# Handshake that lets the weight stream refill the ring after the layer-0 recurrence has used the ring as score storage

A Trainium2 kernel in raw Bass, reviewed for correctness before it was run.

## The reference

~~~python
import math
import jax, jax.numpy as jnp
from jax import lax
import numpy as np
D_MODEL = 1024
BATCH = 1
SEQ = 512
DEPTH = 2
GDN_HEADS = 4
GDN_DK = 128
GDN_DV = 128
GDN_CONV = 4
GDN_CHUNK = 64
RWKV_HEADS = 8
RWKV_N = 64
RWKV_DECAY_LORA = 64
RWKV_AAA_LORA = 64
RWKV_GATE_LORA = 128
RWKV_LN_EPS = 64e-5
NSA_HEADS = 16
NSA_GROUPS = 2
NSA_HD = 64
CMP_LEN = 32
CMP_STRIDE = 16
CMP_HIDDEN = 256
SEL_BLOCK = 64
SEL_TOPN = 16
WINDOW = 512
NSA_QBLOCK = 64
ROPE_THETA = 500000.0
ROPE_DIM = NSA_HD // 4
D_FF = 4 * D_MODEL
NORM_EPS = 1e-6
GDN_QK_W = GDN_HEADS * GDN_DK
GDN_V_W = GDN_HEADS * GDN_DV
GDN_CONV_W = 2 * GDN_QK_W + GDN_V_W
GDN_W = GDN_CONV_W + GDN_V_W + 2 * GDN_HEADS
RWKV_W = RWKV_HEADS * RWKV_N
RWKV_IN_W = 3 * RWKV_W + RWKV_DECAY_LORA + RWKV_AAA_LORA + RWKV_GATE_LORA
AB_IN_W = GDN_W + RWKV_IN_W
AB_OUT_W = GDN_V_W + RWKV_W
NSA_KV_W = NSA_GROUPS * NSA_HD
NSA_IN_W = NSA_HEADS * NSA_HD + 6 * NSA_KV_W + 3 * NSA_HEADS
NSA_OUT_W = NSA_HEADS * NSA_HD
N_EVEN = (DEPTH + 1) // 2
N_ODD = DEPTH // 2
kernel_name = 'hybrid_gdn_rwkv7_nsa_trunk'
def rmsnorm(x, w):
    x32 = x.astype(jnp.float32)
    y = x32 * lax.rsqrt(jnp.mean(x32 * x32, axis=-1, keepdims=True) + NORM_EPS)
    return (y * w.astype(jnp.float32)).astype(x.dtype)
def l2norm(x):
    return x * lax.rsqrt(jnp.sum(x * x, axis=-1, keepdims=True) + 1e-6)
def partial_rotary(x, pos):
    half = ROPE_DIM // 2
    inv_freq = ROPE_THETA ** (-jnp.arange(half, dtype=jnp.float32) * (2.0 / ROPE_DIM))
    ang = pos.astype(jnp.float32)[:, None, :, None] * inv_freq
    cos = jnp.cos(ang).astype(x.dtype)
    sin = jnp.sin(ang).astype(x.dtype)
    x1, x2, rest = x[..., :half], x[..., half:ROPE_DIM], x[..., ROPE_DIM:]
    return jnp.concatenate([x1 * cos - x2 * sin, x2 * cos + x1 * sin, rest], axis=-1)
def masked_softmax(s, mask):
    s = jnp.where(mask, s.astype(jnp.float32), -jnp.inf)
    m = jnp.max(s, axis=-1, keepdims=True)
    m = jnp.where(jnp.isfinite(m), m, 0.0)
    e = jnp.where(mask, jnp.exp(s - m), 0.0)
    return e / jnp.maximum(jnp.sum(e, axis=-1, keepdims=True), 1e-30)
def causal_dwconv(x, w):
    return lax.conv_general_dilated(
        x, w[:, None, :].astype(x.dtype), window_strides=(1,),
        padding=[(w.shape[0] - 1, 0)], dimension_numbers=('NWC', 'WIO', 'NWC'),
        feature_group_count=x.shape[-1])
def gated_delta_chunked(q, k, v, beta, g):
    B_, H_, T_, dk = q.shape
    dv = v.shape[-1]
    C = GDN_CHUNK
    NC = T_ // C
    q = q.reshape(B_, H_, NC, C, dk)
    k = k.reshape(B_, H_, NC, C, dk)
    v = v.reshape(B_, H_, NC, C, dv)
    beta = beta.reshape(B_, H_, NC, C)
    gc = jnp.cumsum(g.reshape(B_, H_, NC, C), axis=-1)
    tril = jnp.tril(jnp.ones((C, C), bool))
    strict = jnp.tril(jnp.ones((C, C), bool), -1)
    decay = jnp.exp(jnp.where(tril, gc[..., :, None] - gc[..., None, :], -jnp.inf))
    a_mat = jnp.where(strict, beta[..., :, None] * jnp.einsum('bhncd,bhned->bhnce', k, k) * decay, 0.0)
    rhs = jnp.concatenate([v * beta[..., None], k * (beta * jnp.exp(gc))[..., None]], axis=-1)
    sol = lax.linalg.triangular_solve(a_mat + jnp.eye(C, dtype=a_mat.dtype), rhs,
                                      left_side=True, lower=True, unit_diagonal=True)
    u, w = sol[..., :dv], sol[..., dv:]
    intra = jnp.where(tril, jnp.einsum('bhncd,bhned->bhnce', q, k) * decay, 0.0)
    q_g = q * jnp.exp(gc)[..., None]
    k_g = k * jnp.exp(gc[..., -1:] - gc)[..., None]
    g_last = jnp.exp(gc[..., -1])
    def step(S, inp):
        u_n, w_n, q_n, k_n, a_n, gl = inp
        v_new = u_n - jnp.einsum('bhcd,bhdv->bhcv', w_n, S)
        o = jnp.einsum('bhcd,bhdv->bhcv', q_n, S) + jnp.einsum('bhce,bhev->bhcv', a_n, v_new)
        S = S * gl[..., None, None] + jnp.einsum('bhcd,bhcv->bhdv', k_n, v_new)
        return S, o
    xs = tuple(jnp.moveaxis(t, 2, 0) for t in (u, w, q_g, k_g, intra, g_last))
    S0 = jnp.zeros((B_, H_, dk, dv), jnp.float32)
    _, o = lax.scan(step, S0, xs)
    return jnp.moveaxis(o, 0, 2).reshape(B_, H_, T_, dv)
def gdn_mixer(f, conv_w, a_log, dt_bias, norm_w):
    B_, T_, _ = f.shape
    qkv = jax.nn.silu(causal_dwconv(f[..., :GDN_CONV_W], conv_w))
    q = qkv[..., :GDN_QK_W]
    k = qkv[..., GDN_QK_W:2 * GDN_QK_W]
    v = qkv[..., 2 * GDN_QK_W:]
    z = f[..., GDN_CONV_W:GDN_CONV_W + GDN_V_W]
    b = f[..., GDN_CONV_W + GDN_V_W:GDN_CONV_W + GDN_V_W + GDN_HEADS]
    a = f[..., GDN_CONV_W + GDN_V_W + GDN_HEADS:]
    def heads(t, d):
        return t.reshape(B_, T_, GDN_HEADS, d).transpose(0, 2, 1, 3)
    q = l2norm(heads(q, GDN_DK)) * GDN_DK ** -0.5
    k = l2norm(heads(k, GDN_DK))
    v = heads(v, GDN_DV)
    beta = jax.nn.sigmoid(b).transpose(0, 2, 1)
    g = (-jnp.exp(a_log) * jax.nn.softplus(a + dt_bias)).transpose(0, 2, 1)
    o = gated_delta_chunked(q, k, v, beta, g).transpose(0, 2, 1, 3)
    o = rmsnorm(o, norm_w) * jax.nn.silu(z.reshape(B_, T_, GDN_HEADS, GDN_DV))
    return o.reshape(B_, T_, GDN_V_W)
def rwkv7_mixer(f, mu, w0, w2, a0, a2, g2, k_k, k_a, r_k, ln_w, ln_b):
    B_, T_, _ = f.shape
    f_prev = jnp.concatenate([jnp.zeros_like(f[:, :1]), f[:, :-1]], axis=1)
    f = f + (f_prev - f) * mu
    W = RWKV_W
    r, k, v = f[..., :W], f[..., W:2 * W], f[..., 2 * W:3 * W]
    o0 = 3 * W
    wd = f[..., o0:o0 + RWKV_DECAY_LORA]
    ad = f[..., o0 + RWKV_DECAY_LORA:o0 + RWKV_DECAY_LORA + RWKV_AAA_LORA]
    gd = f[..., o0 + RWKV_DECAY_LORA + RWKV_AAA_LORA:]
    w_log = -jax.nn.softplus(-(w0 + jnp.tanh(wd) @ w2)) - 0.5
    decay = jnp.exp(-jnp.exp(w_log))
    a = jax.nn.sigmoid(a0 + ad @ a2)
    g = jax.nn.sigmoid(gd) @ g2
    def heads(t):
        return t.reshape(B_, T_, RWKV_HEADS, RWKV_N)
    kk = l2norm(heads(k * k_k))
    k = k * (1.0 + (a - 1.0) * k_a)
    r_h, k_h, v_h, w_h, a_h = heads(r), heads(k), heads(v), heads(decay), heads(a)
    def step(S, inp):
        r_t, w_t, k_t, v_t, kk_t, a_t = inp
        sa = jnp.einsum('bhvk,bhk->bhv', S, -kk_t)
        S = (S * w_t[:, :, None, :] + sa[..., None] * (kk_t * a_t)[:, :, None, :]
             + v_t[..., None] * k_t[:, :, None, :])
        return S, jnp.einsum('bhvk,bhk->bhv', S, r_t)
    xs = tuple(jnp.moveaxis(t, 1, 0) for t in (r_h, w_h, k_h, v_h, kk, a_h))
    S0 = jnp.zeros((B_, RWKV_HEADS, RWKV_N, RWKV_N), jnp.float32)
    _, y = lax.scan(step, S0, xs)
    y = jnp.moveaxis(y, 0, 1)
    mean = jnp.mean(y, axis=-1, keepdims=True)
    var = jnp.mean(jnp.square(y - mean), axis=-1, keepdims=True)
    y = ((y - mean) * lax.rsqrt(var + RWKV_LN_EPS)).reshape(B_, T_, W) * ln_w + ln_b
    bonus = jnp.sum(r_h * k_h * r_k, axis=-1, keepdims=True) * v_h
    return (y + bonus.reshape(B_, T_, W)) * g
def compress_blocks(t, pe, w1, w2):
    B_, G_, T_, d = t.shape
    c = t.reshape(B_, G_, T_ // CMP_STRIDE, CMP_STRIDE, d)
    blocks = jnp.concatenate([c[:, :, :-1], c[:, :, 1:]], axis=3) + pe
    h = jax.nn.silu(blocks.reshape(B_, G_, -1, CMP_LEN * d) @ w1)
    return h @ w2
def nsa_mixer(f, pos, pe_k, w1_k, w2_k, pe_v, w1_v, w2_v):
    B_, T_, _ = f.shape
    H, G, D = NSA_HEADS, NSA_GROUPS, NSA_HD
    HPG = H // G
    QW, KV = H * D, G * D
    q = f[..., :QW].reshape(B_, T_, H, D).transpose(0, 2, 1, 3)
    k_c, v_c, k_s, v_s, k_w, v_w = [
        f[..., QW + i * KV:QW + (i + 1) * KV].reshape(B_, T_, G, D).transpose(0, 2, 1, 3)
        for i in range(6)]
    gates = jax.nn.sigmoid(f[..., QW + 6 * KV:]).reshape(B_, T_, H, 3).transpose(0, 2, 1, 3)
    q = partial_rotary(q, pos) * D ** -0.5
    k_s = partial_rotary(k_s, pos)
    k_w = partial_rotary(k_w, pos)
    n_cmp = T_ // CMP_STRIDE - 1
    kc = partial_rotary(compress_blocks(k_c, pe_k, w1_k, w2_k), pos[:, CMP_LEN - 1::CMP_STRIDE])
    vc = compress_blocks(v_c, pe_v, w1_v, w2_v)
    n_sel = T_ // SEL_BLOCK
    n_top = min(SEL_TOPN, n_sel)
    ks_blk = k_s.reshape(B_, G, n_sel, SEL_BLOCK, D)
    vs_blk = v_s.reshape(B_, G, n_sel, SEL_BLOCK, D)
    pad = ((0, 0), (0, 0), (WINDOW, 0), (0, 0))
    kw_pad = jnp.pad(k_w, pad)
    vw_pad = jnp.pad(v_w, pad)
    c_start = jnp.arange(n_cmp) * CMP_STRIDE
    s_start = jnp.arange(n_sel) * SEL_BLOCK
    overlap = jnp.clip(jnp.minimum(c_start[:, None] + CMP_LEN, s_start[None, :] + SEL_BLOCK)
                       - jnp.maximum(c_start[:, None], s_start[None, :]), 0, None).astype(jnp.float32) / CMP_LEN
    cmp_end = c_start + CMP_LEN - 1
    sel_id = jnp.arange(n_sel)
    bi = jnp.arange(B_)[:, None, None, None]
    gi = jnp.arange(G)[None, :, None, None]
    def q_block(i):
        s = i * NSA_QBLOCK
        t = s + jnp.arange(NSA_QBLOCK)
        qb = lax.dynamic_slice_in_dim(q, s, NSA_QBLOCK, axis=2).reshape(B_, G, HPG, NSA_QBLOCK, D)
        sc = jnp.einsum('bghqd,bgnd->bghqn', qb, kc, preferred_element_type=jnp.float32)
        p_c = masked_softmax(sc, cmp_end[None, :] <= t[:, None])
        o_c = jnp.einsum('bghqn,bgnd->bghqd', p_c, vc)
        imp = jnp.einsum('bghqn,nj->bgqj', p_c, overlap)
        cur = t[:, None] // SEL_BLOCK
        valid = sel_id[None, :] <= cur
        forced = (sel_id[None, :] == 0) | (sel_id[None, :] == cur) | (sel_id[None, :] == cur - 1)
        score = jnp.where(valid, jnp.where(forced, jnp.inf, imp), -jnp.inf)
        _, idx = lax.top_k(score, n_top)
        ksel = ks_blk[bi, gi, idx].reshape(B_, G, NSA_QBLOCK, n_top * SEL_BLOCK, D)
        vsel = vs_blk[bi, gi, idx].reshape(B_, G, NSA_QBLOCK, n_top * SEL_BLOCK, D)
        kpos = (idx[..., None] * SEL_BLOCK + jnp.arange(SEL_BLOCK)).reshape(B_, G, NSA_QBLOCK, -1)
        ss = jnp.einsum('bghqd,bgqkd->bghqk', qb, ksel, preferred_element_type=jnp.float32)
        p_s = masked_softmax(ss, (kpos <= t[:, None])[:, :, None])
        o_s = jnp.einsum('bghqk,bgqkd->bghqd', p_s, vsel)
        kwb = lax.dynamic_slice_in_dim(kw_pad, s, WINDOW + NSA_QBLOCK, axis=2)
        vwb = lax.dynamic_slice_in_dim(vw_pad, s, WINDOW + NSA_QBLOCK, axis=2)
        kp = s - WINDOW + jnp.arange(WINDOW + NSA_QBLOCK)
        wmask = (kp[None, :] >= 0) & (kp[None, :] <= t[:, None]) & (kp[None, :] > t[:, None] - WINDOW)
        sw = jnp.einsum('bghqd,bgkd->bghqk', qb, kwb, preferred_element_type=jnp.float32)
        p_w = masked_softmax(sw, wmask)
        o_w = jnp.einsum('bghqk,bgkd->bghqd', p_w, vwb)
        gb = lax.dynamic_slice_in_dim(gates, s, NSA_QBLOCK, axis=2).reshape(B_, G, HPG, NSA_QBLOCK, 3)
        o = gb[..., 0:1] * o_c + gb[..., 1:2] * o_s + gb[..., 2:3] * o_w
        return o.reshape(B_, H, NSA_QBLOCK, D)
    o = lax.map(q_block, jnp.arange(T_ // NSA_QBLOCK))
    return o.transpose(1, 0, 3, 2, 4).reshape(B_, T_, H * D)
def setup_inputs(seed: int = 0) -> dict:
    key = jax.random.key(seed)
    keys = iter(jax.random.split(key, 40))
    def nrm(shape, scale):
        return jax.random.normal(next(keys), shape, jnp.float32) * scale
    def gain(shape):
        return 1.0 + 0.05 * jax.random.normal(next(keys), shape, jnp.float32)
    def unif(shape, lo, hi):
        return jax.random.uniform(next(keys), shape, jnp.float32, lo, hi)
    E, O = N_EVEN, N_ODD
    x = nrm((BATCH, SEQ, D_MODEL), 1.0)
    positions = (jax.random.randint(next(keys), (BATCH, 1), 0, 1024, dtype=jnp.int32)
                 + jnp.arange(SEQ, dtype=jnp.int32)[None, :])
    dt = jnp.exp(unif((E, GDN_HEADS), math.log(1e-3), math.log(1e-1)))
    return {
        'x': x,
        'positions': positions,
        'norm_mix_pre': gain((DEPTH, D_MODEL)),
        'norm_mix_post': gain((DEPTH, D_MODEL)),
        'norm_ffn_pre': gain((DEPTH, D_MODEL)),
        'norm_ffn_post': gain((DEPTH, D_MODEL)),
        'w_ffn_up': nrm((DEPTH, D_MODEL, D_FF), D_MODEL ** -0.5),
        'w_ffn_down': nrm((DEPTH, D_FF, D_MODEL), D_FF ** -0.5),
        'ab_w_in': nrm((E, D_MODEL, AB_IN_W), D_MODEL ** -0.5),
        'ab_w_out': nrm((E, AB_OUT_W, D_MODEL), AB_OUT_W ** -0.5),
        'gdn_conv': nrm((E, GDN_CONV, GDN_CONV_W), GDN_CONV ** -0.5),
        'gdn_a_log': jnp.log(unif((E, GDN_HEADS), 1.0, 16.0)),
        'gdn_dt_bias': dt + jnp.log(-jnp.expm1(-dt)),
        'gdn_norm': gain((E, GDN_DV)),
        'rwkv_mu': unif((E, RWKV_IN_W), 0.0, 1.0),
        'rwkv_w0': unif((E, RWKV_W), -6.0, -1.0),
        'rwkv_w2': nrm((E, RWKV_DECAY_LORA, RWKV_W), 0.5 * RWKV_DECAY_LORA ** -0.5),
        'rwkv_a0': nrm((E, RWKV_W), 0.1),
        'rwkv_a2': nrm((E, RWKV_AAA_LORA, RWKV_W), 0.5 * RWKV_AAA_LORA ** -0.5),
        'rwkv_g2': nrm((E, RWKV_GATE_LORA, RWKV_W), RWKV_GATE_LORA ** -0.5),
        'rwkv_k_k': 0.85 + nrm((E, RWKV_W), 0.05),
        'rwkv_k_a': gain((E, RWKV_W)),
        'rwkv_r_k': nrm((E, RWKV_HEADS, RWKV_N), 0.1),
        'rwkv_ln_w': gain((E, RWKV_W)),
        'rwkv_ln_b': nrm((E, RWKV_W), 0.01),
        'nsa_w_in': nrm((O, D_MODEL, NSA_IN_W), D_MODEL ** -0.5),
        'nsa_w_out': nrm((O, NSA_OUT_W, D_MODEL), NSA_OUT_W ** -0.5),
        'nsa_pe_k': nrm((O, CMP_LEN, NSA_HD), 0.1),
        'nsa_w1_k': nrm((O, CMP_LEN * NSA_HD, CMP_HIDDEN), (CMP_LEN * NSA_HD) ** -0.5),
        'nsa_w2_k': nrm((O, CMP_HIDDEN, NSA_HD), CMP_HIDDEN ** -0.5),
        'nsa_pe_v': nrm((O, CMP_LEN, NSA_HD), 0.1),
        'nsa_w1_v': nrm((O, CMP_LEN * NSA_HD, CMP_HIDDEN), (CMP_LEN * NSA_HD) ** -0.5),
        'nsa_w2_v': nrm((O, CMP_HIDDEN, NSA_HD), CMP_HIDDEN ** -0.5),
    }
def reference(x, positions, norm_mix_pre, norm_mix_post, norm_ffn_pre, norm_ffn_post,
              w_ffn_up, w_ffn_down, ab_w_in, ab_w_out, gdn_conv, gdn_a_log, gdn_dt_bias,
              gdn_norm, rwkv_mu, rwkv_w0, rwkv_w2, rwkv_a0, rwkv_a2, rwkv_g2, rwkv_k_k,
              rwkv_k_a, rwkv_r_k, rwkv_ln_w, rwkv_ln_b, nsa_w_in, nsa_w_out, nsa_pe_k,
              nsa_w1_k, nsa_w2_k, nsa_pe_v, nsa_w1_v, nsa_w2_v):
    h = x
    for layer in range(DEPTH):
        u = rmsnorm(h, norm_mix_pre[layer])
        j = layer // 2
        if layer % 2 == 0:
            f = (u @ ab_w_in[j]).astype(jnp.float32)
            o_a = gdn_mixer(f[..., :GDN_W], gdn_conv[j], gdn_a_log[j], gdn_dt_bias[j], gdn_norm[j])
            o_b = rwkv7_mixer(f[..., GDN_W:], rwkv_mu[j], rwkv_w0[j], rwkv_w2[j], rwkv_a0[j],
                              rwkv_a2[j], rwkv_g2[j], rwkv_k_k[j], rwkv_k_a[j], rwkv_r_k[j],
                              rwkv_ln_w[j], rwkv_ln_b[j])
            mix = jnp.concatenate([o_a, o_b], axis=-1).astype(h.dtype) @ ab_w_out[j]
        else:
            f = u @ nsa_w_in[j]
            o_c = nsa_mixer(f, positions, nsa_pe_k[j], nsa_w1_k[j], nsa_w2_k[j],
                            nsa_pe_v[j], nsa_w1_v[j], nsa_w2_v[j])
            mix = o_c.astype(h.dtype) @ nsa_w_out[j]
        h = h + rmsnorm(mix, norm_mix_post[layer])
        u = rmsnorm(h, norm_ffn_pre[layer])
        ff = jnp.square(jax.nn.relu(u @ w_ffn_up[layer])) @ w_ffn_down[layer]
        h = h + rmsnorm(ff, norm_ffn_post[layer])
    return h
_drawn_inputs = setup_inputs
def setup_inputs(seed=0):
    import zlib
    import numpy as np
    out = dict(_drawn_inputs(seed))
    spreads = {}
    factors = {'rwkv_w2': 4.991, 'rwkv_a0': 2.697, 'rwkv_k_k': 2.682, 'rwkv_ln_b': 7.624, 'nsa_pe_k': 8.0}
    for name, (base, spread) in spreads.items():
        noise = np.random.default_rng([zlib.crc32(name.encode()), seed]).standard_normal(out[name].shape)
        drawn = base * np.exp(spread * noise) if base else spread * noise
        out[name] = __import__('jax').numpy.asarray(drawn.astype(out[name].dtype))
    for name, factor in factors.items():
        out[name] = (out[name] * factor).astype(out[name].dtype)
    return out
~~~

## The kernel before

This version failed with a data race:

~~~text
RaceCondition: Single-core race (core 0)
WRITE(ring) without proper synchronization with prior op READ(ring) which is PE instruction #1804, but this WRITE is only synchronized with PE instructions through #1798. The current op is SDMA packets on HWDGE queue of SP (qSPDynamicHW) engines 0,1,2,3,4,5,6,7,8,9,10,11,12,13,14,15 (#35 on engine 0).
Prior Instruction I-2629 :  PE Matmult out=[dt.float32@bank5_set:[[512, 128], [1, 64]]] in=[dt.float32@Ub_set:[[512, 128], [1, 64]], dt.float32@ring_set+128:[[4096, 128], [1, 128]]] start_tensor_calc=False stop_tensor_calc=False tile_size=(128, 128) tile_position=(0, 0) 
Current Instruction I-123 :  SP DMACopy out=[dt.float32@ring_set:[[4096, 128], [1, 1024]], R64[SP_bcreg0_lo:SP_bcreg0_hi]] in=[dt.float32@in_wstream_dram_set:R[SP_tmp_121][[1024, 128], [1, 1024]], R64[SP_bcreg0_lo:SP_bcreg0_hi]] queue=qSPDynamicHW mode=Copy oob_is_err=True cce_op=AluOpType.bypass single_packet=False ant_dge_precooked=True  update:S[w_loaded0]+=16
~~~

Parts that the change does not touch are left out, as marked.

~~~python
from contextlib import ExitStack
import numpy as np
import concourse.bass as bass
from concourse import mybir
F32 = mybir.dt.float32
F32R = mybir.dt.float32r
I32 = mybir.dt.int32
ALU = mybir.AluOpType
ACT = mybir.ActivationFunctionType
AX = mybir.AxisListType
P = 128
T = 512
NT = T // P
D = 1024
KD = D // P
FF = 4096
NF = FF // P
RING = 4
GH, RH = 4, 8
RP = RH // 2
PAD = 4
EPS = 1e-6
LN_EPS = 64e-5
QH, KG, HD = 16, 2, 64
HPG = QH // KG
NCMP = 32
HALF = 8
LEVELS = 7
# ... lines 29 to 33 left out
C_CMP = 120
C_OUT1 = 128
C_MLP1 = 136
N_CHUNK = 200
# ... lines 38 to 43 left out
CONST_PARTS = [("ident", P), ("ones", P), ("strict", P), ("incl", P), ("bones", P), ("cum", 2 * P),
               ("pairs", P), ("same", (LEVELS - 1) * P), ("row", 31), ("rows2", 32), ("neg", P), ("cmask", NT * NCMP), ("cneg", NT * NCMP),
               ("ifreq", HALF), ("hsel", 4), ("eps", 4)]
C_OFF, C_N = columns(CONST_PARTS)
PAR_PARTS = [("conv", 48), ("gnorm", 1), ("mu", 14),
             ("k_k", 4), ("k_a", 4), ("r_k", 4), ("a0", 4), ("pe_k", 16), ("pe_v", 16),
             ("w2a2", 512), ("g2", 512), ("w2k", 128), ("w2v", 128), ("alog", 4), ("dtb", 4), ("w0", 512)]
P_OFF, P_N = columns(PAR_PARTS)
# ... lines 52 to 97 left out
def program(nc, wstream, x, pos, params, consts, rows, out):
    with ExitStack() as ctx:
        sems = {}
        def sem(name):
            if name not in sems:
                sems[name] = ctx.enter_context(nc.semaphore(name))
            return sems[name]
        def sb(name, shape, dt=F32, c=ctx):
            return c.enter_context(nc.sbuf_tensor(name, shape, dt))
        bank = [ctx.enter_context(nc.psum_tensor(f"bank{i}", [P, 512], F32)) for i in range(8)]
# ... lines 108 to 111 left out
        rowbuf = sb("rowbuf", [P, D])
        spare = sb("spare", [P, 1])
        spare_act = sb("spare_act", [P, 1])
        st = sb("st", [P, 32])
        def C(name):
            return con[:, C_OFF[name][0]:C_OFF[name][1]]
        def PR(name):
            return par[:, P_OFF[name][0]:P_OFF[name][1]]
        ident, ones, incl, bones = C("ident"), C("ones"), C("incl"), C("bones")
        eps = C("eps")[:, 0:1]
        ln_eps = C("eps")[:, 1:2]
        x_d = x.rearrange("(i p) d -> p i d", p=P)
        out_d = out.rearrange("(i p) d -> p i d", p=P)
        def dense(c, tag):
            return [sb(f"{n}{tag}", [P, k, w], F32R, c=c) for n, k, w in
                    (("uh", KD, T), ("ul", KD, T), ("wh", RING, D), ("wl", RING, D))]
        l0 = ExitStack()
        fT = sb("fT", [P, 26, PAD + T], c=l0)
        z = sb("z", [P, NT, 512], c=l0)
        lws = sb("lws", [P, NT, 512], c=l0)
        gst = sb("gst", [P, 4, 16], c=l0)
        gs = sb("gs", [P, NT, 7, GH], c=l0)
        QB, KB, VB, RB, KRB, VRB, WA, GD = 0, 4, 8, 12, 16, 20, 24, 25
        bonus = sb("bonus", [P, NT, RH], c=l0)
        l0p = ExitStack()
        D0 = dense(l0p, "0")
        utok0 = sb("utok0", [P, 2, D], c=l0p)
        baT = sb("baT", [2 * GH, T], c=l0p)
        tmpc = sb("tmpc", [P, 2, T], c=l0p)
        tmpd = sb("tmpd", [P, 2, T], c=l0p)
        l0p.close()
        kkT = sb("kkT", [P, 4, T], c=l0)
        aT = sb("aT", [P, 4, T], c=l0)
        l0s = ExitStack()
        sq = sb("sq", [P, 2, T], c=l0s)
        nr = sb("nr", [16, T], c=l0s)
        spread = sb("spread", [P, 12, P], c=l0s)
        rk = sb("rk", [P, 4, T], c=l0s)
        l0s.close()
        l0t = ExitStack()
        exq = sb("exq", [P, RP, 2 * P], c=l0t)
        exn = sb("exn", [P, RP, P], c=l0t)
        est = sb("est", [P, NT, 2, RP], c=l0t)
        e12 = sb("e12", [P, RP], c=l0t)
        RA = sb("RA", [P, 2, RP, 2, P], c=l0t)
        Xb = sb("Xb", [P, 6, P], c=l0t)
        U = sb("U", [P, 6, P], c=l0t)
        Ti = sb("Ti", [P, 6, 2, P], c=l0t)
        TT = sb("TT", [P, 12, P], c=l0t)
        gB = sb("gB", [P, GH, P], c=l0t)
        Dn = sb("Dn", [P, 2, GH, P], c=l0t)
        Ds = sb("Ds", [P, 2, GH, P], c=l0t)
        S = sb("S", [P, GH, P], c=l0t)
        Sr = sb("Sr", [P, RP, P], c=l0t)
        VN = sb("VN", [P, GH, P], c=l0t)
        Wb = sb("Wb", [P, 512], c=l0t)
        Ub = sb("Ub", [P, 512], c=l0t)
        Ac = sb("Ac", [P, 2, 6, P], c=l0t)
        Tc = sb("Tc", [P, 6, P], c=l0t)
        SC = [x[:, :, :].rearrange("p a (b c) -> p (a b) c", b=2) for x in (xres, ring)]
        l0t.close()
        l0m = ExitStack()
        o_n = sb("o_n", [P, NT, 512], c=l0m)
        y_n = sb("y_n", [P, NT, 512], c=l0m)
        t1 = sb("t1", [P, NT, 512], c=l0m)
        t2 = kkT
        hst = sb("hst", [P, 8, NT, RH], c=l0m)
        l0m.close()
        l0.close()
        ml = ExitStack()
        HF = NF // 2
        mh = ExitStack()
        hh = sb("hh", [P, HF, T], F32R, c=mh)
        hl = sb("hl", [P, HF, T], F32R, c=mh)
        mh.close()
        utok = sb("utok", [P, 2, D], c=ml)
        sb("rest", [P, 2 * HF * T - 2 * D], c=ml)
        wh_m, wl_m = (sb(n, [P, RING, D], F32R, c=ml) for n in ("wh_m", "wl_m"))
        ffo = sb("ffo", [P, NT, D], c=ml)
        prerow = sb("prerow", [P, D], c=ml)
        uh_m, ul_m = (sb(n, [P, KD, T], F32R, c=ml) for n in ("uh_m", "ul_m"))
        DM = [uh_m, ul_m, wh_m, wl_m]
        hraw = sb("hraw", [P, 2, T], c=ml)
        ml.close()
        def meet(eng, n):
            eng.drain().then_inc(sem("stage_done"), 1)
            eng.wait_ge(sem("stage_done"), 4 * n)
        slot_sems = [sem(f"w_loaded{s}") for s in range(RING)]
        def slot(c):
            return ring[:, c % RING, :]
        def stream(sp):
            for c in range(RING):
                sp.dma_start(slot(c), wstream[c]).then_inc(slot_sems[c], 16)
            first = C_OUT0 // RING - 1
            def refill(it, c, base):
                sp.wait_ge(sem("w_lo"), it * RING + (base + c + 1))
                sp.dma_start(slot(c), wstream[bass.ds(it * RING + (base + RING + c), 1)].rearrange("a p d -> (a p) d")).then_inc(slot_sems[c], 16)
            with sp.Fori(0, first) as it:
                for c in range(RING):
                    refill(it, c, 0)
            sp.wait_ge(sem("scores_read"), 1)
            with sp.Fori(0, N_CHUNK // RING - 1 - first) as it:
                for c in range(RING):
                    refill(it, c, first * RING)
        def split_hi(a, dn, c, it=0, per=0):
            a.e.wait_ge(slot_sems[c % RING], it * (16 * per // RING) + 16 * (c // RING + 1))
            a.e.wait_ge(sem("w_used"), it * per + c + 1)
            a.sig(a.e.activation(dn[2][:, c % RING, :], slot(c), ACT.Copy), sem("w_hi"), it * per + c + 1)
        def used(eng, c, it=0, per=0):
            eng.wait_ge(sem("w_used"), it * per + (c + 1 + RING))
        def split_lo(v, dn, c, it=0, per=0):
            v.e.wait_ge(sem("w_hi"), it * per + c + 1)
            v.sig(v.e.tensor_tensor(dn[3][:, c % RING, :], slot(c), dn[2][:, c % RING, :].bitcast(F32), ALU.subtract), sem("w_lo"), it * per + c + 1)
        def weights(pe, c, it=0, per=0):
            pe.wait_ge(sem("w_lo"), it * per + c + 1)
        def mm3(pe, out, lh, ll, rh, rl, start, stop):
            pe.matmul(out, lh, rh, start=start, stop=False)
            pe.matmul(out, lh, rl, start=False, stop=False)
            return pe.matmul(out, ll, rh, start=False, stop=stop)
        NORM_TURN = (0, 2, 3, 5)
        def norm_pe(pe, c, ut):
            if c == 2:
                pe.wait_ge(sem("right_out"), 12)
            elif c % 2:
                pe.wait_ge(sem("ffo_left"), 4 * (c // 2) + 4)
                pe.wait_ge(sem("ffo_right"), 4 * (c // 2) + 4)
            for i in range(NT):
                pe.wait_ge(sem("norm_u"), 4 * c + i + 1)
                for k in range(KD):
                    ins = pe.transpose(bank[2 * i + k // 4][:, (k % 4) * P:(k % 4 + 1) * P],
                                       ut[:, i % 2, k * P:(k + 1) * P], ident)
                ins.then_inc(sem("turned"), 1)
        def turned(dn, i, h):
            v = (slice(None), slice(4 * h, 4 * h + 4), slice(i * P, (i + 1) * P))
            return dn[0][v], dn[1][v], bank[2 * i + h][:, :].rearrange("p (k t) -> p k t", k=4)
        def norm_act(a, c, dn, ut):
            def high(i):
                a.e.wait_ge(sem("turned"), 4 * NORM_TURN[c] + i + 1)
                for h in range(2):
                    hi, _, src = turned(dn, i, h)
                    a.sig(a.e.activation(hi, src, ACT.Copy), sem("high_done"), 8 * NORM_TURN[c] + 2 * i + h + 1)
            for i in range(NT):
                if c > 0:
                    a.e.wait_ge(sem("x_updated"), 4 * (c - 1) + i + 1)
                if i >= 2:
                    a.e.wait_ge(sem("turned"), 4 * NORM_TURN[c] + i - 1)
                a.link(a.e.activation(ut[:, i % 2, :], xres[:, i, :], ACT.Square, accum_out=st[:, i:i + 1]))
                a.sig(a.e.activation(st[:, 4 + i:5 + i], st[:, i:i + 1], ACT.Sqrt, bias=eps, scale=1.0 / D),
                      sem("norm_root"), 4 * c + i + 1)
                if i >= 1:
                    high(i - 1)
            high(NT - 1)
        def norm_dve(v, c, dn, ut, row):
            def low(i):
                for h in range(2):
                    hi, lo, src = turned(dn, i, h)
                    v.e.wait_ge(sem("high_done"), 8 * NORM_TURN[c] + 2 * i + h + 1)
                    v.link(v.e.tensor_tensor(lo, src, hi.bitcast(F32), ALU.subtract))
            v.e.wait_ge(sem("pre_loaded"), 16 * (c + 1))
            for i in range(NT):
                v.e.wait_ge(sem("norm_root"), 4 * c + i + 1)
                v.link(v.e.reciprocal(st[:, 8 + i:9 + i], st[:, 4 + i:5 + i]))
                v.sig(v.e.scalar_tensor_tensor(ut[:, i % 2, :], xres[:, i, :], st[:, 8 + i:9 + i], row[:, :], ALU.mult, ALU.mult),
                      sem("norm_u"), 4 * c + i + 1)
                if i >= 1:
                    low(i - 1)
            low(NT - 1)
        def pre_in(act, c, row):
            act.dma_start(row[:, :], rows[5 + c:6 + c, :].to_broadcast([P, D])).then_inc(sem("pre_loaded"), 16)
        def post_act(a, c, ready, scratch):
            for i in range(NT):
                ready(i)
                if i >= 2:
                    a.e.wait_ge(sem("post_root"), 4 * c + i - 1)
                a.link(a.e.activation(scratch(i), ffo[:, i, :], ACT.Square, accum_out=st[:, 16 + i:17 + i]))
                a.sig(a.e.activation(st[:, 20 + i:21 + i], st[:, 16 + i:17 + i], ACT.Sqrt, bias=eps, scale=1.0 / D),
                      sem("post_root"), 4 * c + i + 1)
        def post_dve(v, c, ready):
            v.e.wait_ge(sem("row_loaded"), 16 * (c + 1))
            ready(0)
            for i in range(NT):
                if i + 1 < NT:
                    ready(i + 1)
                v.e.wait_ge(sem("post_root"), 4 * c + i + 1)
                v.link(v.e.reciprocal(st[:, 24 + i:25 + i], st[:, 20 + i:21 + i]))
                v.link(v.e.scalar_tensor_tensor(ffo[:, i, :], ffo[:, i, :], st[:, 24 + i:25 + i], rowbuf[:, :],
                                                ALU.mult, ALU.mult))
                v.sig(v.e.tensor_tensor(xres[:, i, :], xres[:, i, :], ffo[:, i, :], ALU.add),
                      sem("x_updated"), 4 * c + i + 1)
        N_LOOP, BODY, NTB = 3, 8, 27
        def F(b):
            return fT[:, b, PAD:]
        def blk_of(it, s, lo=PAD, n=T):
            b = it * 4 + (s if s < 4 else 8 + s)
            return fT[:, bass.ds(b, 1), lo:lo + n].rearrange("p a t -> p (a t)")
        def proj0_pe(pe):
            uh, ul, wh, wl = D0
            def blk(c, b, it, per, wait):
                weights(pe, c, it, per)
                pe.wait_ge(sem("fT_even" if b % 2 == 0 else "fT_odd"), wait)
                for k in range(KD):
# ... lines 313 to 335 left out
            for c in (N_IN0,):
                pass_over(pe, c)
                pe.sem_inc(sem("w_used"), 1)
        def pass_over(pe, c):
            pe.wait_ge(slot_sems[c % RING], 16 * (c // RING + 1))
            pe.wait_ge(sem("w_lo"), c)
            for nm in ("w_hi", "w_lo"):
                pe.sem_inc(sem(nm), 1)
        def proj0_dve(v):
            v.e.sem_inc(sem("fT_even"), 4)
            v.e.sem_inc(sem("shifted"), 2)
            def conv(it, s):
                if s % 2 == 1:
# ... lines 349 to 393 left out
        def proj0_pool(g):
            g.e.sem_inc(sem("diff"), 1)
            with g.e.Fori(0, N_LOOP) as it:
                for s in range(4, BODY):
# ... lines 398 to 407 left out
        def proj0_act(a):
            a.e.sem_inc(sem("fT_odd"), 4)
            a.e.sem_inc(sem("silu"), 2)
            with a.e.Fori(0, N_LOOP) as it:
                for s in range(BODY):
# ... lines 413 to 435 left out
        def elem0_dve(v):
# ... lines 437 to 460 left out
            v.e.wait_ge(sem("gate_a"), 1)
            sp = gst[:, 2, :].rearrange("p (i h) -> p i h", i=NT)
            g3 = gst[:, 3, 0:4].unsqueeze(1).to_broadcast([P, NT, GH])
            v.link(v.e.tensor_tensor(sp, sp, g3, ALU.mult))
            v.sig(v.e.tensor_scalar(gs[:, :, 0, :], sp, -1.0, None, ALU.mult), sem("g_done"), 1)
            v.link(v.e.tensor_copy(gs[:, :, 3, :], gst[:, 0, :].rearrange("p (i h) -> p i h", i=NT)))
            v.link(v.e.tensor_scalar(gs[:, :, 6, :], gst[:, 0, :].rearrange("p (i h) -> p i h", i=NT), -1.0, None, ALU.mult))
# ... lines 468 to 547 left out
        T_PER, X_PER = 3 * LEVELS, 3 * (LEVELS - 1)
        SCORE_BANKS = (5, 6, 7, 5, 6, 7, 5, 6)
        U_BANKS = (3, 4, 3)
# ... lines 551 to 582 left out
        def chunk_pe(pe):
# ... lines 584 to 638 left out
                turn(7, lambda q: aT[:, q, tok(n)])
            def turn_kt(n):
                pe.wait_ge(sem("sc_sb"), RH * n + 7)
                turn(5, lambda q: fT[:, KRB + q, tcol(n)])
            def turn_vr(n):
                pe.wait_ge(sem("sc_sb"), RH * n + 8)
                turn(6, lambda q: fT[:, VRB + q, tcol(n)])
            def turn_a(n):
                for g in range(3):
                    if g == 0:
                        pe.wait_ge(sem("qk_masked"), 2 * n + 2)
                    else:
                        pe.wait_ge(sem("sc_sb"), RH * n + 4 * g)
                    if n:
                        pe.wait_ge(sem("tt_sb"), 3 * (n - 1) + g + 1)
                    for q in range(4):
                        ins = pe.transpose(bank[g][:, q * P:(q + 1) * P], A_of(n, 2 * g + q // 2)[:, q % 2, :], ident)
                    ins.then_inc(sem("a_turned"), 1)
            def level_x(n, lv):
                for g in range(3):
                    at = X_PER * n + 3 * (lv - 1) + g + 1
                    pe.wait_ge(sem("ac_in"), at)
                    pe.wait_ge(sem("t_sb"), T_PER * n + 3 * (lv - 1) + g + 1)
                    for q in range(2):
                        pr = 2 * g + q
                        ins = pe.matmul(as_half(bank[g][:, q * P:(q + 1) * P], lv), Ac[:, lv % 2, pr, :], half_of(Ti[:, pr], lv, 0),
                                        start=True, stop=True)
                    ins.then_inc(sem("x_ready"), 1)
                for g in range(3):
                    pe.wait_ge(sem("tc_sb"), X_PER * n + 3 * (lv - 1) + g + 1)
                    if lv == 1 and n and g < 2:
                        pe.wait_ge(sem("o_done" if g else "s_done"), n)
                    if g == 2:
                        pe.wait_ge(sem("u_sb"), X_PER * n + 3 * (lv - 1) + 1)
                    for q in range(2):
                        ins = pe.transpose(bank[U_BANKS[g]][:, q * P:(q + 1) * P], Tc[:, 2 * g + q, :], ident)
                    ins.then_inc(sem("u_turned"), 1)
            def level_y(n, lv):
                for g in range(3):
                    at = X_PER * n + 3 * (lv - 1) + g + 1
                    pe.wait_ge(sem("x_sb"), at)
                    pe.wait_ge(sem("u_sb"), at)
                    for q in range(2):
                        pr = 2 * g + q
                        ins = pe.matmul(bank[g][:, q * P:(q + 1) * P], U[:, pr, :], Xb[:, pr, :], start=True, stop=True)
                    ins.then_inc(sem("y_ready"), 1)
            def turn_t(n):
                for g in range(3):
                    pe.wait_ge(sem("t_sb"), T_PER * n + X_PER + g + 1)
                    for q in range(4):
                        ins = pe.transpose(bank[g][:, q * P:(q + 1) * P], Ti[:, 2 * g + q // 2, q % 2, :], ident)
                    ins.then_inc(sem("tt_turned"), 1)
            def recur(m):
                last = m == NT - 1
                hv = lambda x, p, h: x[:, VRB + p, PAD + m * P + 64 * (h % 2):PAD + m * P + 64 * (h % 2) + 64]
                pe.wait_ge(sem("vrt_sb"), min(m + 2, NT))
                if m:
                    pe.wait_ge(sem("s_done"), m)
                    for h in range(GH):
                        ins = pe.matmul(bank[3][:, h * P:(h + 1) * P], fT[:, KB + h, tcol(m)], S[:, h, :], start=True, stop=True)
                    ins.then_inc(sem("ks_ready"), 1)
                    for h in range(GH):
                        ins = pe.matmul(bank[4][:, h * P:(h + 1) * P], fT[:, QB + h, tcol(m)], S[:, h, :], start=True, stop=True)
                    ins.then_inc(sem("o1_ready"), 1)
                    pe.wait_ge(sem("state_done"), m)
                for p in range(RP):
                    if m:
                        pe.matmul(bank[5][:, p * P:(p + 1) * P], RA[:, m % 2, p, 0, :], Sr[:, p, :], start=True, stop=False)
                    for h in (2 * p, 2 * p + 1):
                        ins = pe.matmul(bank[5][:, 64 * h:64 * h + 64], SC[m % 2][:, h, 256:384], hv(fT, p, h), start=not m, stop=not m or h % 2 == 1)
                ins.then_inc(sem("w_ready"), 1)
                pe.wait_ge(sem("tt_sb"), 3 * m + 1)
                if m:
                    pe.wait_ge(sem("vv_done"), m)
                for h in range(GH):
                    ins = pe.matmul(bank[6][:, h * P:(h + 1) * P], TT[:, h, :], fT[:, VB + h, tcol(m)], start=True, stop=True)
                ins.then_inc(sem("vn_ready"), 1)
                pe.wait_ge(sem("tt_sb"), 3 * m + 3)
                pe.wait_ge(sem("w_sb"), m + 1)
                for h in range(RH):
                    ins = pe.matmul(bank[7][:, 64 * h:64 * h + 64], TT[:, 4 + h, :], Wb[:, 64 * h:64 * h + 64], start=True, stop=True)
                ins.then_inc(sem("ur_ready"), 1)
                pe.wait_ge(sem("vn_sb"), m + 1)
                if not last:
                    for h in range(GH):
                        ins = pe.matmul(bank[3][:, h * P:(h + 1) * P], lws[:, m, h * P:(h + 1) * P], VN[:, h, :], start=True, stop=True)
                    ins.then_inc(sem("s_ready"), 1)
                if m:
                    pe.wait_ge(sem("o1_sb"), m)
                for h in range(GH):
                    ins = pe.matmul(bank[4][:, h * P:(h + 1) * P], Dn[:, m % 2, h, :], VN[:, h, :], start=True, stop=True)
                ins.then_inc(sem("o2_ready"), 1)
                pe.wait_ge(sem("ub_sb"), m + 1)
                for p in range(RP):
                    if m:
                        pe.matmul(bank[5][:, p * P:(p + 1) * P], RA[:, m % 2, p, 1, :], Sr[:, p, :], start=True, stop=False)
                    for h in (2 * p, 2 * p + 1):
                        pe.matmul(bank[5][:, 64 * h:64 * h + 64], SC[m % 2][:, h, 128:256], Ub[:, 64 * h:64 * h + 64], start=not m, stop=False)
                        ins = pe.matmul(bank[5][:, 64 * h:64 * h + 64], SC[m % 2][:, h, 384:512], hv(fT, p, h), start=False, stop=not m or h % 2 == 1)
                ins.then_inc(sem("yr_ready"), 1)
                if last:
                    pe.sem_inc(sem("scores_read"), 1)
                if not last:
                    for h in range(RH):
                        p, r = h // 2, slice(64 * (h % 2), 64 * (h % 2) + 64)
                        dst = bank[6][r, 64 * p:64 * p + 64]
                        pe.matmul(dst, aT[:, p, m * P + r.start:m * P + r.stop], Ub[:, 64 * h:64 * h + 64], start=True, stop=False)
                        ins = pe.matmul(dst, fT[:, KRB + p, PAD + m * P + r.start:PAD + m * P + r.stop], hv(fT, p, h), start=False, stop=True)
                    ins.then_inc(sem("p_ready"), 1)
            pe.wait_ge(sem("state_init"), 1)
            gates(0)
            cumulate(0)
            turn_v(0)
            turn_k(0)
            products(0)
            for p in range(RP):
                scores(0, p)
            turn_nb(0)
            turn_kt(0)
            turn_vr(0)
            for k in range(NT):
                ahead = k + 1 < NT
                turn_a(k)
                if k:
                    recur(k - 1)
                level_x(k, 1)
                if ahead:
                    gates(k + 1)
                    cumulate(k + 1)
                level_y(k, 1)
                if ahead:
                    turn_v(k + 1)
                    turn_k(k + 1)
                level_x(k, 2)
                if ahead:
                    products(k + 1)
                level_y(k, 2)
                level_x(k, 3)
                if ahead:
                    scores(k + 1, 0)
                level_y(k, 3)
                if ahead:
                    scores(k + 1, 1)
                level_x(k, 4)
                if ahead:
                    scores(k + 1, 2)
                level_y(k, 4)
                if ahead:
                    scores(k + 1, 3)
                level_x(k, 5)
                if ahead:
                    turn_nb(k + 1)
                    turn_kt(k + 1)
                level_y(k, 5)
                if ahead:
                    turn_vr(k + 1)
                level_x(k, 6)
                level_y(k, 6)
                turn_t(k)
            recur(NT - 1)
        def chunk_act(a):
            e = a.e
            def exps(n):
                for c in range(2):
                    two = bank[5 + c][:, :].rearrange("p (b t) -> p b t", b=2)
                    e.wait_ge(sem("cum_ready"), 2 * n + c + 1)
                    e.activation(exq[:, 2 * c:2 * c + 2, :], two, ACT.Exp)
                    e.activation(exn[:, 2 * c:2 * c + 2, :], two[:, :, P:2 * P], ACT.Exp, scale=-1.0)
                    e.activation(est[:, n, 0, 2 * c:2 * c + 2], two[:, :, 0], ACT.Exp, scale=-1.0)
                    e.activation(est[:, n, 1, 2 * c:2 * c + 2], two[:, :, 2 * P - 1], ACT.Exp).then_inc(sem("cum_read"), 1)
            def decays(n):
                e.wait_ge(sem("d_made"), n + 1)
                e.activation(Dn[:, n % 2], Dn[:, n % 2], ACT.Exp).then_inc(sem("d_exp"), 1)
            def values(n):
                e.wait_ge(sem("pre_turned"), 5 * n + 1)
                e.activation(fT[:, VB:VB + 4, tcol(n)], b4(7), ACT.Copy).then_inc(sem("vgt_sb"), 1)
            def keys(n):
                e.wait_ge(sem("pre_turned"), 5 * n + 2)
                for h in range(GH):
                    ins = e.activation(lws[:, n, h * P:(h + 1) * P], b4(5)[:, h, :], ACT.Copy, scale=gcol(n, 4, h))
                ins.then_inc(sem("kdt_sb"), 1)
            def turned_nb(n):
                e.wait_ge(sem("pre_turned"), 5 * n + 3)
                e.activation(aT[:, :, tok(n)], b4(7), ACT.Copy)
            def turned_kt(n):
                e.wait_ge(sem("pre_turned"), 5 * n + 4)
                e.activation(fT[:, KRB:KRB + 4, tcol(n)], b4(5), ACT.Copy)
            def turned_vr(n):
                e.wait_ge(sem("pre_turned"), 5 * n + 5)
                e.activation(fT[:, VRB:VRB + 4, tcol(n)], b4(6), ACT.Copy).then_inc(sem("vrt_sb"), 1)
            def level_u(n, lv):
                for g in range(3):
                    e.wait_ge(sem("t_sb"), T_PER * n + 3 * (lv - 1) + g + 1)
                    src = half_of(Ti[:, 2 * g:2 * g + 2].rearrange("p a b c -> p (a b) c"), lv, 1)
                    dst = Tc[:, 2 * g:2 * g + 2, :].rearrange("p a c -> p (a c)")
                    e.activation(as_half(dst, lv), src, ACT.Copy).then_inc(sem("tc_sb"), 1)
                for g in range(3):
                    e.wait_ge(sem("u_turned"), X_PER * n + 3 * (lv - 1) + g + 1)
                    e.activation(U[:, 2 * g:2 * g + 2, :], b4(U_BANKS[g])[:, 0:2, :], ACT.Copy).then_inc(sem("u_sb"), 1)
            def turned_t(n):
                for g in range(3):
                    e.wait_ge(sem("tt_turned"), 3 * n + g + 1)
# ... lines 841 to 884 left out
        def chunk_dve(v):
# ... lines 886 to 933 left out
            def recur(m):
                last = m == NT - 1
                if not last:
                    e.wait_ge(sem("s_ready"), m + 1)
                    for h in range(GH):
# ... lines 939 to 948 left out
                else:
                    e.tensor_copy(o, b4(4)).then_inc(sem("o_done"), 1)
                e.wait_ge(sem("yr_ready"), m + 1)
                e.tensor_copy(fT[:, RB:RB + 4, tcol(m)], b4(5)).then_inc(sem("y_done"), 1)
                if not last:
                    e.wait_ge(sem("cum_read"), 2 * m + 4)
                    v.link(e.tensor_tensor(e12[:, :], est[:, m, 1, :], est[:, m + 1, 0, :], ALU.mult))
# ... lines 956 to 1030 left out
        def out0_act(a):
# ... lines 1032 to 1035 left out
            a.link(e.activation(z[:, :, :], z[:, :, :], ACT.Silu))
            e.sem_inc(sem("z_silu"), 1)
            for i in range(NT):
                e.wait_ge(sem("normed"), 12 + i + 1)
# ... lines 1040 to 1136 left out
        MB = 2 * HF
# ... lines 1138 to 1143 left out
        def mlp_pe(pe, first, c):
            uh, ul, wh, wl = DM
            for it in range(2):
# ... lines 1147 to 1157 left out
                for half in range(2):
# ... lines 1159 to 1161 left out
                    for j in range(HF // 2):
                        ch = first + HF + half * HF // 2 + j
                        weights(pe, ch, it, MB)
                        pe.wait_ge(sem("h_lo"), it * HF + (2 * HF * c + (2 * j + 2 if half == 0 else HF)))
                        last = it == 1 and half == 1 and j == HF // 2 - 1
                        order = [(2 * j + k, i) for i in range(NT) for k in range(2)] if last else [(2 * j + k, i) for k in range(2) for i in range(NT)]
                        for f, i in order:
                            if last and f % 2 == 0 and i > 0:
                                ins.then_inc(sem("tile_done"), 1)
                            w = slice((f % 2) * 512, (f % 2 + 1) * 512)
# ... lines 1172 to 1190 left out
        def mlp_dve(v, first, c):
            e, hb = v.e, 2 * HF * c
            for nm in ("right_out", "left_out"):
                e.sem_inc(sem(nm), 4)
            e.sem_inc(sem("hraw_free"), 2)
            for it in range(2):
                for s in range(MB):
# ... lines 1198 to 1203 left out
                    if 1 <= s <= HF:
                        e.wait_ge(sem("h_hi"), it * HF + (hb + s))
                        v.sig(e.tensor_tensor(hl[:, s - 1, :], hraw[:, (s - 1) % 2, :], hh[:, s - 1, :].bitcast(F32), ALU.subtract), sem("h_lo"), it * HF + (hb + s))
                        e.sem_inc(sem("hraw_free"), 1)
                    for half, end in ((0, HF + HF // 2 - 1), (1, MB - 1)):
                        if s == end and (it, half) != (1, 1):
# ... lines 1210 to 1222 left out
        KVW = 2 * HD
        QW = QH * HD
# ... lines 1225 to 1248 left out
        XP = sb("XP", [P, 2, 16, KG, NCMP], c=l1a)
# ... lines 1250 to 1272 left out
        KC, VC, KS, VS, KW, VW = (QW + i * KVW for i in range(6))
        GT = QW + 6 * KVW
        GROUP_W = [512, 512, 512, GT + 3 * QH - 1536]
# ... lines 1276 to 1306 left out
        TWO_PI = (6.28125, 0.0019350051879882812, 3.019916050561733e-07)
        ROUND = 12582912.0
# ... lines 1309 to 1372 left out
        def prep_dve(v):
            e = v.e
            e.wait_ge(sem("angles"), 2)
            for off, nh in ((0, QH), (KS, 2), (KW, 2)):
# ... lines 1377 to 1379 left out
                rotary(v, x[:, :, :, 0:HALF], x[:, :, :, HALF:2 * HALF], sn, cs, t)
                e.sem_inc(sem("rotated"), 1)
            e.wait_ge(sem("c_turned"), 4)
            for b, off in enumerate((KS, KW)):
# ... lines 1384 to 1386 left out
            for kv in range(2):
                pe_c = PR("pe_k" if kv == 0 else "pe_v")
                for gr in range(KG):
                    e.wait_ge(sem("x2_done"), 2 * kv + gr + 1)
                    for half in range(2):
                        src = X2[:, kv, gr, 16 * half:16 * half + 512].rearrange("p (n b two) -> p b n two", b=8, two=2)[:, :, :, 0]
                        pw = pe_c[:, 8 * half:8 * half + 8].unsqueeze(2).to_broadcast([P, 8, NCMP])
                        v.link(e.tensor_tensor(XP[:, kv, 8 * half:8 * half + 8, gr, :], src, pw, ALU.add))
                e.sem_inc(sem("xp_done"), 1)
            for n in range(20):
                hi, lo, src, scale = split_task(n)
# ... lines 1398 to 1405 left out
            for m in range(2):
                for gr in range(KG):
                    src = hcT[:, 2 + m, gr * NCMP:(gr + 1) * NCMP].unsqueeze(1).to_broadcast([P, 4, NCMP])
                    v.link(e.tensor_copy(hrep[:, m, gr], src))
            e.sem_inc(sem("hrep_done"), 1)
            e.wait_ge(sem("kc_ready"), 1)
            v.link(e.tensor_copy(kcs[:, :], bank[3][0:64, 0:64]))
# ... lines 1413 to 1494 left out
        OC = ((6, 7), (0, 1))
# ... lines 1496 to 1549 left out
        UNITS = [(hb, b, i) for hb in range(2) for b in range(2) for i in range(NT)]
        NU, NBLK, LEAD = len(UNITS), QH // 2, 3
        SC_FREE, PB_FREE, PT_FREE, O_FREE = 4, 4, 4, 2
# ... lines 1553 to 1570 left out
        def att_pe(pe):
            pe.sem_inc(sem("p_turned"), PB_FREE)
            pe.sem_inc(sem("pv_done"), PT_FREE)
            def scores(it, n0, u):
                hb, b, i = UNITS[u % NU]
# ... lines 1576 to 1584 left out
                if u % 8 == 7:
                    pe.wait_ge(sem("s_psum"), it * NU + (n0 + u + 1))
                    pe.sem_inc(sem("q_free"), 1)
            def turn(it, n0, u):
                hb, b, i = UNITS[u]
# ... lines 1590 to 1594 left out
            def values(it, n0, u):
# ... lines 1596 to 1604 left out
                ins.then_inc(sem("pv_done"), 1)
            def block(it, blk, first, last):
                n0 = blk * NU
                for u in range(NU):
                    if not last or u + LEAD < NU:
                        scores(it, n0, u + LEAD)
                    turn(it, n0, u)
                    if not first or u >= 2:
                        values(it, n0, u - 2)
                if last:
                    values(it, n0, NU - 2)
                    values(it, n0, NU - 1)
# ... lines 1617 to 1627 left out
        def att_act(a):
            e = a.e
            e.sem_inc(sem("p_sb"), SC_FREE)
            e.sem_inc(sem("pT_odd"), 1)
            def block(it, blk, first, last):
                n0 = blk * NU
                for u, (hb, b, i) in enumerate(UNITS):
# ... lines 1635 to 1639 left out
                    e.activation(pb[:, u % 4, 0:w], bank[u % 4][:, 0:w], ACT.Exp, bias=nmax[:, u:u + 1],
                                 accum_out=rsum[:, u:u + 1]).then_inc(sem("p_sb"), 1)
                if last:
                    turned_out(e, it, n0, NU - 3)
                    turned_out(e, it, n0, NU - 1)
            over_blocks(e, block)
        def att_dve(v):
            e = v.e
            e.sem_inc(sem("pT_even"), 1)
            e.sem_inc(sem("combined"), O_FREE)
            def combine(it, n0, hb):
                h = n0 // 8 + hb
# ... lines 1652 to 1659 left out
                v.link(e.tensor_tensor(y, y, om[:, 0], ALU.add))
            def block(it, blk, first, last):
                n0 = blk * NU
                for u, (hb, b, i) in enumerate(UNITS):
# ... lines 1664 to 1670 left out
                    if u == 5 and not first:
                        combine(it, n0, -1)
                if last:
                    turned_out(e, it, n0, NU - 2)
                    combine(it, n0, 1)
# ... lines 1676 to 1694 left out
        @block.sync
        def _(sp):
            sp.dma_start(con[:, :], consts).then_inc(sem("con_loaded"), 16)
            sp.dma_start(xres[:, :, :], x_d).then_inc(sem("x_moved"), 16)
            sp.dma_start(par[:, :], params).then_inc(sem("par_loaded"), 16)
            stream(sp)
        @block.gpsimd
        def _(pool):
# ... lines 1703 to 1731 left out
        def _(pe):
            pe.sem_inc(sem("w_used"), RING)
            pe.wait_ge(sem("con_loaded"), 16)
            norm_pe(pe, 0, utok0)
# ... lines 1736 to 1859 left out
def kernel(**inputs):
# ... lines 1861 to 1908 left out
    for name, a in (("wstream", stream), ("x", w["x"][0]), ("pos", pos), ("params", params), ("consts", constants()), ("rows", rows)):
        a = _np.ascontiguousarray(a)
        arrays[f"in_{name}_dram"] = a
        args.append(nc.dram_tensor(f"in_{name}_dram", a.shape, _mybir.dt.from_np(a.dtype), kind="ExternalInput").ap())
    out = nc.dram_tensor("out_0_dram", (T, D), _mybir.dt.float32, kind="ExternalOutput").ap()
# ... lines 1914 to 1917 left out
~~~

## The change

The weight ring lends its SBUF to the layer-0 chunk stage, where `SC[1]` keeps the score blocks of the odd chunks. The SP stream must therefore hold back the output-projection weights until the tensor engine has finished with those scores. The change makes SP wait for `yr_ready` to reach `NT`, the count carried by the last y-matmul of each chunk, and drops the separate `scores_read` semaphore. Weights for the next stage can then still be prefetched before the chunk stage has fully ended.

~~~diff
--- before.py
+++ after.py
@@ -208,9 +208,9 @@
                 sp.dma_start(slot(c), wstream[bass.ds(it * RING + (base + RING + c), 1)].rearrange("a p d -> (a p) d")).then_inc(slot_sems[c], 16)
             with sp.Fori(0, first) as it:
                 for c in range(RING):
                     refill(it, c, 0)
-            sp.wait_ge(sem("scores_read"), 1)
+            sp.wait_ge(sem("yr_ready"), NT)
             with sp.Fori(0, N_CHUNK // RING - 1 - first) as it:
                 for c in range(RING):
                     refill(it, c, first * RING)
         def split_hi(a, dn, c, it=0, per=0):
@@ -735,10 +735,8 @@
                     for h in (2 * p, 2 * p + 1):
                         pe.matmul(bank[5][:, 64 * h:64 * h + 64], SC[m % 2][:, h, 128:256], Ub[:, 64 * h:64 * h + 64], start=not m, stop=False)
                         ins = pe.matmul(bank[5][:, 64 * h:64 * h + 64], SC[m % 2][:, h, 384:512], hv(fT, p, h), start=False, stop=not m or h % 2 == 1)
                 ins.then_inc(sem("yr_ready"), 1)
-                if last:
-                    pe.sem_inc(sem("scores_read"), 1)
                 if not last:
                     for h in range(RH):
                         p, r = h // 2, slice(64 * (h % 2), 64 * (h % 2) + 64)
                         dst = bank[6][r, 64 * p:64 * p + 64]
~~~

## The check

The check is the build for the chip, then a run in the instruction-level simulator with its race detector on. The run must end, and the outputs must be finite and agree with the reference within bounds. The ways it can end:

A. it passes
B. a data race: two accesses to the same memory (SBUF, PSUM or DRAM) that nothing orders, a PSUM bank conflict among them
C. a semaphore race: a wait that different increments can meet, or an increment or clear that is not ordered with a wait and can change what the wait sees
D. deadlock or hang: instructions wait on each other for ever, whether the build finds the cycle, the simulator stops, or the run times out
E. NaN or inf turns up in an output or on the way
F. wrong values: finite, but they differ from the reference by more than the check allows
G. a read of memory that was never written or still holds another tile's data, or an access out of bounds
H. the build refuses the kernel: no space, an operand or instruction that the hardware rules do not allow, or a check of the builder such as low-precision accumulation
I. the chip stops the program with an error

## The review, before the run

**The reported race.** `SC` is built from `(xres, ring)`, so chunks 1 and 3 keep their scores in `ring`. The prior read, `ring_set+128` into bank5 with `Ub`, is the h = 0 matmul of the y loop in `recur(3)`.

The old signal was `pe.sem_inc(sem("scores_read"), 1)`, an instruction of the sequencer. The Trainium skill, in "PSUM — Partial Sum Buffer", says that such an instruction waits only for earlier work to be dispatched. A completion signal has to sit on the producing matmul or a later one, or on a drain after it, or follow a wait that covers it.

The tool's numbers agree. Before #1804 stand one `RA` matmul and four o2 matmuls, so #1798 is the last `ur_ready` matmul. PE knew of its completion through `ub_sb`.

**The new signal.** `ins.then_inc(sem("yr_ready"), 1)` sits on the p = 3, h = 7 matmul that reads `SC[m % 2][:, h, 384:512]`. That is the last read of `SC` in `recur`. PE matmuls finish in program order, so its completion covers #1804 and the rest of the y loop.

**Counts.** `recur` runs for m = 0, 1, 2 inside the k loop and once as `recur(NT - 1)`. The increment is outside every condition, so `yr_ready` ends at 4 = `NT`. It reaches 4 only through m = 3. The visible code has no other increment and no clear. DVE waits on it at `m + 1`, and a second waiter consumes nothing.

**Other users of `ring` before the refill.**
- Score evacuations into `SC[1]`: PE waits for `sc_sb` up to `RH * n + 8` in `turn_vr`, long before `recur(3)`. These writes are ordered through PE.
- `turn_a` reads the score blocks on PE, earlier in program order.
- If `Ac` is built from the A blocks by another engine, PE waits for `ac_in` at every level, so those reads are covered too.
- ACT and DVE reads of the last streamed weights: SP waits for `w_lo`. DVE raises it after waiting for `w_hi`, so both readers are covered.
- After y, only the P matmuls follow. They read `aT`, `fT` and `Ub`, and are skipped for the last chunk.

**Stream arithmetic.** The first loop loads through chunk `first * RING + 3 = C_OUT0 - 1`. The second starts at `C_OUT0`, with `w_lo` thresholds from `first * RING + 1`. Neither is altered. Each slot has its own load semaphore.

**Deadlock.** SP blocks only after all chunks below `C_OUT0` have been issued. The chunk stage needs no weights, so PE does not depend on the blocked DMA. The remaining danger is a hidden wait on `scores_read`, for instance around reloading `xres`, which `SC[0]` overwrites. The only two visible uses are both changed.

**Similar signals elsewhere.** DVE and ACT use `sem_inc` after `v.sig` or `a.link`. Their arguments suggest that they wait for completion, though their bodies are not shown. `q_free` follows a wait on `s_psum`, so the score matmuls have finished. `pass_over` followed by `pe.sem_inc(sem("w_used"), 1)` could overtake a matmul's own increment. The draining `meet` between stages should cover that, but the code is partly hidden.

**PSUM and numerics.** The y groups on bank 5 open and close one after another per p (or per h for m = 0), so no start flag clears a group that is still open. Shapes, dtypes and values are untouched.

**Least trust.** The place that deserves least trust is what runs after the old stopping point: the layer-0 output stage, the reload of `xres` and the counts of `w_used`. The failed run did not get that far. Nothing visible there is wrong.

A 0.79, B 0.08, C 0.02, D 0.04, E 0.01, F 0.04, G 0.01, H 0.01, I 0.00

Forecast: A

## The result

The version passed the check. It also gave the right result on a Trainium2 chip.

## Why

**What the failed run fixes.** The write was the SP load of slot 0 of `ring`. The read was a PE matmul of `Ub` and `ring_set+128` into the first 64 columns of bank 5. With `SC` built from `(xres, ring)`, that operand is `SC[1][:, 0, 128:256]`, the h = 0 matmul of the y loop in an odd chunk.

Counting back in code order for m = 3 gives one `RA` matmul (#1803) and four `o2` matmuls (#1799 to #1802). That makes #1798 the last matmul of the `ur_ready` loop. For m = 1 four `s_ready` matmuls would lie in between, so the count fits the last chunk, if waits are not numbered.

**Why the old handshake did not order it.** `pe.sem_inc(sem("scores_read"), 1)` stood after the y loop in the text, but it was a separate sequencer instruction. "PSUM — Partial Sum Buffer" in the Trainium skill says such an increment may fire while a matmul sent earlier is still working. SP therefore inherited only what PE had itself waited for. That ended at #1798, presumably through `pe.wait_ge(sem("ub_sb"), m + 1)`. The increment of `ub_sb` is not printed.

**Why the new one does.** `ins.then_inc(sem("yr_ready"), 1)` is carried by the p = 3, h = 7 matmul on `SC[m % 2][:, h, 384:512]`. This is the last read of `SC` in `recur`. Matmuls complete in issue order, so its increment also covers #1804 and every earlier PE read of the scores.

**The count.** `recur` is called for m = 0, 1 and 2 from `if k: recur(k - 1)` and once as `recur(NT - 1)`. The increment is outside every condition, so `yr_ready` reaches 4 only at m = 3, and `sp.wait_ge(sem("yr_ready"), NT)` asks for 4. DVE's `e.wait_ge(sem("yr_ready"), m + 1)` reads the same counter and does not lower it.

**Small slips that would break it (not run).**
- Waiting for `NT - 1` would let SP go after m = 2, and the loads could overwrite `SC[1]` before chunk 3 reads it.
- Putting the increment on a matmul in the middle of the y loop would leave the later heads uncovered.
- Removing the `sem_inc` but keeping SP's wait on `scores_read` would leave SP waiting for ever.

**No cycle.** In SP's program the wait stands after the first `Fori`, which has issued every chunk below `C_OUT0` (taking `C_OUT0`, whose value is not printed, as a multiple of `RING`). In PE's program the holder is the y loop of `recur(NT - 1)`, whose visible waits name no weight semaphore. SP waits for PE, and no printed line of the chunk stage waits for a chunk that SP holds back.

**The weights already in the slots.** Each refill still waits for `w_lo`. `split_lo` raises it after waiting for `w_hi`, so ACT's and DVE's reads of a split chunk are finished, provided `sig`, whose body is not printed, signals on completion. For the chunk `N_IN0`, which is passed over, PE raises it and nothing reads the slot.

**What decides.** The two versions differ only in this handshake. The first was stopped by the race detector and the second passed, so the changed signal is the cure.

The evidence does not settle which hidden lines order the reload of `xres`, or how `A_of` and `Ac` are laid out. The pass shows only that nothing there failed.

## On a chip

The chip run gave the right result, so nothing stays open for this version on that run. It does not show whether the earlier version would have computed wrong values there, since no chip run of that version is shown. That an increment on a sequencer instruction can run ahead of a matmul on silicon rests on the skill page "PSUM — Partial Sum Buffer".

## The review in hindsight

The forecast of A was right. The deciding step was "A completion signal has to sit on the producing matmul", joined to the count from #1798 to #1804 and to the finding that `yr_ready` reaches 4 only through m = 3. Together they show that the change moves SP's wait to a signal that covers the reported read, instead of moving the same weak signal elsewhere.

Two steps were looser than they read. "DVE raises it after waiting for `w_hi`, so both readers are covered" leaves out `pass_over`, where PE raises `w_hi` and `w_lo` itself with `pe.sem_inc`. For the chunk `N_IN0` that is harmless, because it has no reader, but the step did not say so. "`turn_a` reads the score blocks on PE" took the meaning of `A_of` for granted, and its definition is not printed. The conclusion holds either way for PE reads, since all of them precede the y loop's last matmul.

## What to carry to other kernels

When a buffer is handed from an engine to a DMA, check that the semaphore is carried by that engine's last compute instruction that uses the buffer or by a later one, by a drain after it, or by a sequencer increment behind a wait that covers it, and not by a bare sequencer increment placed after it; check the other engines that use the buffer separately. When a handshake is replaced by an existing counter, count its increments over all calls and see that the awaited value can be reached only by the last reader. Where a race report says how far the writer is synchronised, count from that instruction number to the reported one to find which signal falls short.
